# A change to a kernel

A Trainium2 kernel in raw Bass. Each change is traced through the code before it is run; then its result is given, and at the end why.

## The inputs

From the reference program:

~~~python
D_MODEL = 2048
BATCH = 1
SEQ = 256
DEPTH = 1
GRID_W = 64
N_META = 16
EPS = 1e-6
NEG_INF = -1e30
NA_HEADS = 8
NA_HEAD_DIM = 128
NA_WIN_ROWS = 8
NA_WIN_COLS = 16
NA_COL_BLOCK = 16
NA_KEY_COLS = NA_COL_BLOCK + NA_WIN_COLS
MLA_HEADS = 8
MLA_Q_RANK = 512
MLA_KV_RANK = 256
MLA_NOPE_DIM = 128
MLA_ROPE_DIM = 64
MLA_V_DIM = 128
MLA_QK_DIM = MLA_NOPE_DIM + MLA_ROPE_DIM
ROPE_THETA = 10000.0
Q_BLOCK = 128
D_FF = 5632
CONV_W = 3
NA_WIDTH = NA_HEADS * NA_HEAD_DIM
MLA_WIDTH = MLA_HEADS * MLA_V_DIM
D_MIX = NA_WIDTH + MLA_WIDTH
IN_COLS = 3 * NA_WIDTH + MLA_Q_RANK + MLA_KV_RANK + MLA_ROPE_DIM
IN_SPLITS = [NA_WIDTH, 2 * NA_WIDTH, 3 * NA_WIDTH, 3 * NA_WIDTH + MLA_Q_RANK, 3 * NA_WIDTH + MLA_Q_RANK + MLA_KV_RANK]
HEAD_DIM = 128
MOBA_HEADS = 8
MOBA_BLOCK = 256
MOBA_TOPK = 3
MOBA_Q_CHUNK = 32
SB_HEADS = 8
SB_Q_BLOCK = 128
POOL_WINDOWS = (2, 4, 8, 16)
POOL_GROUPS = len(POOL_WINDOWS)
POOL_GROUP = 256
POOL_WIDTH = POOL_GROUP * POOL_GROUPS
N_BRANCH = 3
def setup_inputs(seed=0):
    out = dict(first_inputs(seed))
    for name, value in second_inputs(seed + 1).items():
        if name != "x":
            out[name + "_2"] = value
    return out
def setup_inputs(seed=0):
    import zlib
    import numpy as np
    out = dict(_drawn_inputs(seed))
    spreads = {}
    factors = {'conv_b': 8.0,
     'norm_mix_2': 6.208,
     'norm_ffn_2': 17.829,
     'pool_scale_2': 8.0,
     'norm_final_2': 7.919,
     'rel_bias_2': 4.884}
    for name, (base, spread) in spreads.items():
        noise = np.random.default_rng([zlib.crc32(name.encode()), seed]).standard_normal(out[name].shape)
        drawn = base * np.exp(spread * noise) if base else spread * noise
        out[name] = __import__('jax').numpy.asarray(drawn.astype(out[name].dtype))
    for name, factor in factors.items():
        out[name] = (out[name] * factor).astype(out[name].dtype)
    return out
~~~

## The kernel

This version passes the check below. Parts that the changes do not touch are left out, as marked.

~~~python
from contextlib import ExitStack
import numpy as np
import concourse.bass as bass
from concourse import mybir
F32 = mybir.dt.float32
F32R = mybir.dt.float32r
ACT = mybir.ActivationFunctionType
ALU = mybir.AluOpType
AX_X = mybir.AxisListType.X
P = 128
D = 2048
DB = D // P
# ... lines 13 to 26 left out
FFB = FF // P
# ... lines 28 to 31 left out
NA_WIDE = 216
ROPE = 64
# ... lines 34 to 37 left out
GC = 512
CE = 1024
RING = 4
# ... lines 41 to 44 left out
CF = FFB // 2
# ... lines 46 to 61 left out
def chunks_behind(at, j=0):
    return at.n + j if isinstance(at, At) else at.i * at.chunks + (at.first.n + j)
def groups_behind(at, per, j=0):
# ... lines 65 to 75 left out
def build(nc, hT, wts, vecs, ident, ones, tril, triu, cos_sin, na_bias, moba_bias,
          inv_count, final_row, out):
    NCH = wts.shape[0]
    with ExitStack() as ctx:
        def sb(name, shape, dt=F32):
            return ctx.enter_context(nc.sbuf_tensor(name, shape, dt))
        def sem(name):
            return ctx.enter_context(nc.semaphore(name))
# ... lines 84 to 89 left out
        whi = sb("whi", [P, RING, CE], F32R)
        wlo = sb("wlo", [P, RING, CE], F32R)
# ... lines 92 to 106 left out
        def at(name, offset, shape, dt=F32):
# ... lines 108 to 153 left out
        bias = at("bias", 26112, [P, 3, NA_WIDE])
        bias2 = at("bias2", T0 + 4352, [P, 2, SEQ])
        acts = at("acts", 0, [P, 2, FFB, SEQ], F32R)
        acth, actl = acts[:, 0], acts[:, 1]
# ... lines 158 to 181 left out
        ms = at("ms", T0 - 4 * DB * SEQ, [P, 2, DB, SEQ], F32R)
        mh, ml = ms[:, 0], ms[:, 1]
        def over_x(name, offset, shape):
            return nc.alloc_sbuf_tensor_at(name, shape, F32, offset=x_base + 4 * offset)
        y = over_x("y", 0, [P, 2, D])
        gain_row = over_x("gain_row", 2 * D, [P, D])
        y_sq = over_x("y_sq", 3 * D, [P, 2, GC])
# ... lines 189 to 194 stand in the diff
        kpe_g = quad_b[0:ROPE, 3, :]
        raw_landed = [sem(f"raw_landed{s}") for s in range(RING)]
        hi_ready, lo_ready = sem("hi_ready"), sem("lo_ready")
        chunk_used = sem("chunk_used")
        block_done = sem("block_done")
        bank_free = sem("bank_free")
        group_out = sem("group_out")
        vec_landed, consts_landed, eps_ready = sem("vec_landed"), sem("consts_landed"), sem("eps_ready")
        gains_landed, ones_landed = sem("gains_landed"), sem("ones_landed")
        half_hi_ready = sem("half_hi_ready")
        pair_landed = [sem(f"pair_landed{b}") for b in range(DB // 2)]
        warm_ready = sem("warm_ready")
        cq_scaled = sem("cq_scaled")
        xh_ready = sem("xh_ready")
        sq_ready, sq_used = sem("sq_ready"), sem("sq_used")
        x_ready = sem("x_ready")
        ss_ready, ss_sum, rs_ready = sem("ss_ready"), sem("ss_sum"), sem("rs_ready")
        lat_hi, lat_ready, lat_sum, lat_rs = sem("lat_hi"), sem("lat_ready"), sem("lat_sum"), sem("lat_rs")
        lat_added = sem("lat_added")
        silu_in, silu_out = sem("silu_in"), sem("silu_out")
        act_hi, act_ready, act_turned = sem("act_hi"), sem("act_ready"), sem("act_turned")
        bias_landed, bias_free = sem("bias_landed"), sem("bias_free")
        tables_landed = sem("tables_landed")
        pool_step, pool_ready = sem("pool_step"), sem("pool_ready")
        tri_ready = sem("tri_ready")
        root_sum = sem("root_sum")
        yb_hi, yb_ready = sem("yb_hi"), sem("yb_ready")
# ... lines 222 to 227 stand in the diff
        SB = {s: sem(f"sb_{s}") for s in ("copy", "z", "zs", "ln", "sp", "sh", "sl", "cum", "u", "exp", "a", "pv", "out", "done")}
        class Att:
            def __init__(self, kind, rows, tiles, keys, key_rows, scale, sx, pt, vt, osq, small, ss, windows=None):
                self.sx, self.pt, self.vt, self.osq, self.small, self.ss = sx, pt, vt, osq, small, ss
                self.kind, self.rows, self.tiles, self.keys, self.scale = kind, rows, tiles, keys, scale
                self.nq = rows * tiles
                windows = windows or [(0, (t + 1) * rows if kind == "moba" else keys) for t in range(tiles)]
# ... lines 235 to 262 left out
        AT_IN2 = AT_DOWN.past(4 * CF, 4)
# ... lines 264 to 271 left out
        AT_END = AT_DOWN2.past(4 * CF, 4)
# ... lines 273 to 279 left out
        assert AT_END.n + RING == NCH
# ... lines 281 to 283 left out
            return ap.rearrange("p (r c) -> p c r", r=ROWS)
        def in_columns(ap):
            return ap.rearrange("p (c r) -> p c r", r=ROWS)
        def both_ends(ap):
            return ap.rearrange("p (b m) -> p b m", m=META)[:, ::NA_KEYS // META - 1, :]
        def twice(ap):
            return ap.unsqueeze(1).to_broadcast([P, 2, META])
        def flat(ap):
# ... lines 292 to 297 stand in the diff
            return acc[rows, ob, first:first + n].rearrange("p (a s) -> p s a", s=2)
        def pooled(g, ob):
            return aux[:, 2 * g + ob // 2, ob % 2 * SEQ:(ob % 2 + 1) * SEQ]
        def in_order(ap):
            return ap.rearrange("p (a s) -> p s a", s=2)
        def both_parts(ob):
            return acc[:, ob, 0:2 * SEQ].rearrange("p (k a s) -> p s a k", k=2, s=2)
        def weights_in_turn(ap):
            return ap.rearrange("p (s a) -> p a s", s=2)
# ... lines 307 to 309 left out
        def token_values(t):
            return acc[:, token_bank(t), 0:GC].rearrange("p (e d s) -> p s e d", s=2, e=2)
        def is_rope_keys(at, j):
            return isinstance(at, At) and at.n + j == KPE_CHUNK
        def rope_keys(slot):
            return raw[:, slot, :].rearrange("p (k c) -> p k c", c=ROPE)
        block = ctx.enter_context(nc.Block())
        @block.sync
        def _(sp):
            def load(n, slot):
                sp.dma_start(raw[:, slot, :], wts[bass.ds(n, 1)].rearrange("c p f -> p (c f)"))\
                    .then_inc(raw_landed[slot], 16)
            def load_pair(b):
                sp.dma_start(h[:, 2 * b:2 * b + 2, :], hT[:, 2 * b:2 * b + 2, :]).then_inc(pair_landed[b], 16)
            sp.dma_start(vec[:, 0:DB], vecs[:, 0:DB]).then_inc(gains_landed, 16)
# ... lines 325 to 334 left out
            sp.wait_ge(lo_ready, 1)
# ... lines 336 to 338 left out
            sp.wait_ge(lo_ready, 2)
            load(5, 1)
            sp.wait_ge(lo_ready, 3)
            load(6, 2)
            sp.dma_start(ones_s[:], ones).then_inc(ones_landed, 16)
            sp.wait_ge(lo_ready, 4)
            load(7, 3)
            sp.dma_start(vec[:, DB:NVEC], vecs[:, DB:NVEC]).then_inc(vec_landed, 16)
            for dst, src in ((ident_s[:], ident), (tab[:, 0:2, :], cos_sin)):
                sp.dma_start(dst, src).then_inc(consts_landed, 16)
            with sp.Fori(2, NCH // RING) as i:
# ... lines 350 to 360 stand in the diff
            pool.dma_start(triu_s[:], triu).then_inc(tables_landed, 16)
            pool.dma_start(invc[:], inv_count).then_inc(tables_landed, 16)
            pool.wait_ge(chunk_used, AT_QKV.n)
            pool.sem_inc(bias_free, 1)
            with pool.Fori(0, HEADS) as i:
                pool.wait_ge(bias_free, i + 1)
                pool.dma_start(bias[0:QR], na_bias[bass.ds(i, 1)].rearrange("h q t k -> (h q) t k"))\
                    .then_inc(bias_landed, 16)
            pool.wait_ge(chunk_used, AT_IN2.n + 1)
# ... lines 370 to 383 left out
            for g, w in enumerate(WINDOWS):
                u = qkvu[:, 6 * HEADS + 2 * g:6 * HEADS + 2 * g + 2, :]
                src, step = u, 1
                while step < w:
                    dst = pool_b[:] if step in (2, 8) else pool_a[:]
                    then(pool.tensor_copy(dst[:, :, 0:step], src[:, :, 0:step]))
                    then(pool.tensor_tensor(dst[:, :, step:SEQ], src[:, :, step:SEQ], src[:, :, 0:SEQ - step], ALU.add))
# ... lines 391 to 399 left out
            pool.wait_ge(chunk_used, AT_DOWN2.n)
            pool.dma_start(gain_row[:], final_row).then_inc(row_landed, 16)
        @block.scalar
        def _(act):
            def high_part(at, j):
                j += AHEAD
                act.wait_ge(raw_landed[slot_of(at, j)], loads_of_slot(at, j) * 16)
                if not (isinstance(at, At) and at.n + j < RING):
                    act.wait_ge(chunk_used, chunks_behind(at, j - RING + 1))
                if is_rope_keys(at, j):
                    act.activation(kpe_w[:, :, 0:ROPE], rope_keys(slot_of(at, j)), ACT.Copy).then_inc(hi_ready, 1)
                    return
                act.activation(whi[:, slot_of(at, j), :], raw[:, slot_of(at, j), :], ACT.Copy).then_inc(hi_ready, 1)
# ... lines 413 to 415 left out
            def inv_rms(dst, src, n_features, wait, wait_n, done):
                act.wait_ge(wait, wait_n)
                act.activation(dst, src, ACT.Ln, scale=1.0 / n_features, bias=eps_s[:, 0:1])
                act.drain()
                act.activation(dst, dst, ACT.Exp, scale=-0.5).then_inc(done, 1)
            def residual(at, b0, gain, cols, dst_cols, chunks, evicted, done=2):
# ... lines 422 to 424 left out
                for ob in range(4):
                    act.activation(xh[:, bass.ds(b0 + ob, 1), dst_cols], h[:, bass.ds(b0 + ob, 1), cols],
                                   ACT.Copy, scale=vec[:, bass.ds(b0 + (VEC[gain] + ob), 1)]).then_inc(xh_ready, 1)
                n = cols.stop - cols.start
                act.activation(quad_b[:, :, 0:n], h[:, bass.ds(b0, 4), cols], ACT.Square).then_inc(sq_ready, 1)
            def exponentials(a, hd):
                act.wait_ge(a.s["sx"], hd + 1)
                src = aux if a is MLA else a.sx
                for t in range(a.tiles):
                    n = a.spans[t]
                    last = act.activation(a.sx[0:a.rows, t, 0:n], src[0:a.rows, t, 0:n], ACT.Exp,
                                          bias=a.small[0:a.rows, 0, t:t + 1], scale=1.0,
                                          accum_out=a.small[0:a.rows, 1, t:t + 1])
                last.then_inc(a.s["exp"], 1)
            def copy_transposed(a, hd):
                act.wait_ge(a.s["pt"], hd + 1)
                r = a.kt[0][2]
                if a is not MOBA:
                    act.activation(a.pt[0:r, 0:2, 0:a.nq], aux[0:r, 0:2, 0:a.nq], ACT.Copy).then_inc(a.s["ptc"], 1)
# ... lines 444 to 447 left out
            def copy_values_transposed(a):
                r, r2 = a.kt[0][2], a.kt[2][2]
                if a is NA:
                    act.activation(flat(a.vt), aux[:, 3, 0:3 * P], ACT.Copy).then_inc(a.s["vt"], 1)
                    return
                act.activation(flat(a.vt[0:r, 0:2, :]), aux[0:r, 3, 0:2 * P], ACT.Copy)
                act.activation(a.vt[0:r2, 2, :], aux[0:r2, 3, 2 * P:3 * P], ACT.Copy).then_inc(a.s["vt"], 1)
            def outputs(a, hd, dst, gain):
# ... lines 456 to 462 left out
                act.activation(a.osq[:], aux[:, 3, 0:NQ], ACT.Square).then_inc(a.s["out"], 1)
            def mla_squares(hd):
                if hd == 0:
                    act.wait_ge(bank_free, 4 + 4 * (AT_KVUP.g + 1))
                act.activation(sq2[:, 0, :], flat(qnope[:, bass.ds(hd, 1), :]), ACT.Square)
                act.activation(sq2[:, 1, :], flat(knope[:, bass.ds(hd, 1), :]), ACT.Square).then_inc(MLA.s["sqn"], 1)
                if hd == 0:
                    act.wait_ge(bank_free, 4 + 4 * (AT_KVUP.g + 3))
# ... lines 471 to 481 left out
            def na_squares(hd):
                act.wait_ge(bank_free, 4 + 4 * (AT_QKV.g + 3 * (hd // 4) + 2))
                act.activation(sq2_na[:], qkv[:, 0:2 * HEADS, :].rearrange("p (s e) n -> p s e n", e=HEADS)
                               [:, :, hd, :], ACT.Square).then_inc(NA.s["sq"], 1)
            def na_values(hd):
                act.wait_ge(bank_free, 4 + 4 * (AT_QKV.g + 3 * (hd // 4) + 3))
                v = qkv[:, 2 * HEADS + hd, :]
                act.activation(in_columns(vc_na[:, META:L]), by_column(v[:, META:L]), ACT.Copy)
                act.activation(both_ends(vc_na[:, 0:NA_KEYS]), twice(v[:, 0:META]), ACT.Copy).then_inc(NA.s["vc"], 1)
# ... lines 491 to 501 left out
            def squares_of(q):
                act.activation(squares[:, 4 * q:4 * q + 4, :], h[:, 4 * q:4 * q + 4, :], ACT.Square).then_inc(sq_ready, 1)
# ... lines 504 to 521 left out
            for ob in range(4):
                if ob < 3:
                    act.wait_ge(block_done, ob + 1)
                else:
                    act.wait_ge(chunk_used, CD)
                act.activation(halves(quad_a[:, ob, Q0:L]), bank(ob, NQ), ACT.Copy).then_inc(bank_free, 1)
            high_part(AT_CKV, 0)
            inv_rms(rstd[:], aux[:, 3, 0:L], D, ss_sum, 1, rs_ready)
            def latent(at, k0, blocks, gain, c0):
                act.wait_ge(bank_free, groups_behind(at, 4, 4 + 4))
# ... lines 532 to 660 left out
            for k in range(3):
# ... lines 662 to 673 left out
                act.activation(quad_b[:, :, 0:SEQ], h[:, 4 * k:4 * k + 4, META:L], ACT.Square).then_inc(sq_ready, 1)
# ... lines 675 to 686 left out
            def values_by_token(at, dst):
                act.wait_ge(block_done, groups_behind(at, 3, 1))
                for t in range(2):
                    if t == 1:
                        act.wait_ge(chunk_used, chunks_behind(at, CD))
                    act.activation(dst[:, :, t * P:(t + 1) * P].rearrange("p (s e) d -> p s e d", e=2), token_values(t),
                                   ACT.Copy, scale=roots[:, t:t + 1]).then_inc(bank_free, 2)
# ... lines 694 to 698 left out
            def moba_head(at, i, by_token):
# ... lines 700 to 702 left out
                for j in range(CD):
# ... lines 704 to 708 left out
                    elif j == 5:
                        act.wait_ge(MOBA.s["pv"], i + 1)
                        act.activation(flat(yah[:, bass.ds(i, 1), :]), aux[:, 3, 0:SEQ], ACT.Copy).then_inc(MOBA.s["out"], 1)
# ... lines 712 to 716 left out
            def gates_by_token(at, func=ACT.Sigmoid):
                act.wait_ge(bank_free, groups_behind(at, 4, 4))
                act.wait_ge(block_done, groups_behind(at, 3, 1))
                for t in range(2):
                    if t == 1:
                        act.wait_ge(chunk_used, chunks_behind(at, CD))
                    act.activation(gate_s[:, t, :], acc[:, t, 0:GC], func, scale=roots[:, t:t + 1])\
                        .then_inc(bank_free, 2)
# ... lines 725 to 727 left out
            act.activation(tril_r[:], tril_s[:], ACT.Copy).then_inc(tri_ready, 1)
            with act.Fori(0, 4) as i:
                at = Turn(AT_MERGEA, i, CD + CH, 2)
                for j in range(CD + CH):
# ... lines 732 to 738 left out
                    if step == 0:
                        act.wait_ge(SB["zs"], hd + 1)
                        act.activation(sbl[:], sbz[:], ACT.Abs)
                        act.drain()
                        act.activation(sbl[:], sbl[:], ACT.Exp, scale=-1.0)
                        act.drain()
                        act.activation(sbl[:], sbl[:], ACT.Ln, bias=1.0).then_inc(SB["ln"], 1)
# ... lines 746 to 748 left out
                    elif step == 5:
                        act.wait_ge(SB["pv"], hd + 1)
                        act.activation(flat(ych[:, bass.ds(hd, 1), :]), aux[:, 3, 0:SEQ], ACT.Copy).then_inc(SB["out"], 1)
# ... lines 752 to 754 left out
                    if j in (2, CD):
                        act.wait_ge(SB["sp"], hd + 1)
                        act.activation(sbsh[:], sbs[:], ACT.Copy).then_inc(SB["sh"], 1)
# ... lines 758 to 770 left out
            for g in range(2):
                high_part(AT_MERGEB, g)
                act.wait_ge(chunk_used, AT_POOL.n + g + 1)
                for ob in range(4):
                    k = VEC["pool_scale"] + 4 * g + ob
                    last = act.activation(halves(ybh[:, 4 * g + ob, :]), in_order(pooled(g, ob)), ACT.Copy, scale=vec[:, k:k + 1])
# ... lines 777 to 779 left out
            with act.Fori(0, 3) as i:
# ... lines 781 to 783 left out
                act.activation(mh[:, bass.ds(i * 4, 4), :], turned[:], ACT.Copy).then_inc(m_hi, 1)
# ... lines 785 to 787 left out
            for b in range(2):
                last = act.activation(mh[:, 12 + 2 * b:14 + 2 * b, :].rearrange("p e n -> p (e n)"), aux[:, b, 0:2 * SEQ], ACT.Copy)
# ... lines 790 to 799 left out
            def turned_high(i):
                act.wait_ge(act_turned, i + 1)
                act.activation(acth[:, bass.ds(i * 4, 4), :], turned[:], ACT.Copy).then_inc(act_hi, 1)
# ... lines 803 to 813 left out
            def square_sums(t, k):
                act.wait_ge(bank_free, 4 + 4 * (AT_DOWN2.g + k) + 2 * (t + 1))
                return act.activation(y_sq[:, t, :], y[:, t, k * GC:(k + 1) * GC], ACT.Square, accum_out=sq_sums[:, t, k:k + 1])
            for k in range(4):
                at = AT_DOWN2.past(k * CF, k)
                if k:
                    high_parts(at, 3)
                    for t in range(2):
                        last = square_sums(t, k - 1)
                    last.then_inc(y_squared, 1)
                if k == 0:
# ... lines 825 to 842 stand in the diff
                j += AHEAD
                dve.wait_ge(hi_ready, chunks_behind(at, j + 1))
                if is_rope_keys(at, j):
                    dve.tensor_tensor(kpe_w[:, :, ROPE:2 * ROPE], rope_keys(slot_of(at, j)),
                                      kpe_w[:, :, 0:ROPE].bitcast(F32), ALU.subtract).then_inc(lo_ready, 1)
                    return
                dve.tensor_tensor(wlo[:, slot_of(at, j), :], raw[:, slot_of(at, j), :],
                                  whi[:, slot_of(at, j), :].bitcast(F32), ALU.subtract).then_inc(lo_ready, 1)
# ... lines 851 to 853 left out
            def wait_block(at, chunks, k):
                if k < 3:
                    dve.wait_ge(block_done, groups_behind(at, 3, k + 1))
                else:
                    dve.wait_ge(chunk_used, chunks_behind(at, chunks))
            def times_rms(at, chunks, dst, cols, scale=None, order=range(4)):
                scale = rstd if scale is None else scale
                n = cols.stop - cols.start
                for k, ob in enumerate(order):
                    wait_block(at, chunks, k)
                    dve.tensor_tensor(halves(dst(ob)), bank(ob, n), halves(scale[:, cols]), ALU.mult)\
                        .then_inc(bank_free, 1)
            def sum_parts(at, chunks, dst, ahead=None):
                for ob in range(4):
                    wait_block(at, chunks, ob)
                    dve.tensor_reduce(halves(flat(dst[:, ob:ob + 1, :])), both_parts(ob), AX_X, ALU.add)\
                        .then_inc(bank_free, 1)
                if ahead:
                    low_part(*ahead)
                dve.drain()
# ... lines 874 to 885 left out
            def add_squares(n):
                for half in (2, 1):
                    dve.tensor_tensor(quad_b[:, 0:half, 0:n], quad_b[:, 0:half, 0:n], quad_b[:, half:2 * half, 0:n], ALU.add)
                    dve.drain()
                return dve.tensor_tensor(ss[:, L - n:L], ss[:, L - n:L], quad_b[:, 0, 0:n], ALU.add)
            def residual(at, b0, chunks, gain, cols, dst_cols, xh0, sq0, scale=None, done=2):
                low_parts(at, chunks - (scale is not None), done)
                n = cols.stop - cols.start
                following = shifted(at, chunks, 1)
                if scale is not None:
                    for ob in range(4):
# ... lines 897 to 899 left out
                        dve.tensor_tensor(halves(quad_a[:, ob, 0:n]), bank(ob, n), halves(scale[:, 0:n]), ALU.mult)\
                            .then_inc(bank_free, 1)
                    low_part(following, 0)
                    dve.drain()
# ... lines 904 to 906 left out
                dve.tensor_tensor(hq, hq, quad_a[:, :, 0:n], ALU.add).then_inc(group_out, 1)
# ... lines 908 to 916 left out
            def scaled_scores(a, hd, bias=None, bias_ready=None):
# ... lines 918 to 928 left out
                dve.drain()
# ... lines 930 to 932 left out
            def probabilities(a, hd):
# ... lines 934 to 936 left out
                dve.drain()
# ... lines 938 to 945 left out
            def outputs(a, hd, hi, lo, gain):
# ... lines 947 to 956 left out
                dve.tensor_tensor(a.ss[:, Q0:L], a.ss[:, Q0:L], a.osq[:], ALU.add).then_inc(a.s["done"], 1)
            def rotate(dst, src, step):
                if step != 1:
                    dve.drain()
# ... lines 961 to 974 left out
            def add_query_rope_squares(hd):
                dve.wait_ge(MLA.s["sq"], hd + 1)
                dve.tensor_tensor(sq2[0:ROPE, 0, :], sq2[0:ROPE, 0, :], sqr[:], ALU.add).then_inc(MLA.s["sqa"], 1)
# ... lines 978 to 985 left out
            def mla_rope_normed(hd):
                dve.tensor_tensor(krt[:], kpe, sq2[0:ROPE, 1, :], ALU.mult)
                dve.drain()
# ... lines 989 to 1010 left out
            dve.drain()
            dve.sem_inc(bank_free, 4)
# ... lines 1013 to 1016 left out
            def fold_squares(pair):
# ... lines 1018 to 1020 left out
                dve.drain()
# ... lines 1022 to 1107 left out
            for j in range(6 * CD):
# ... lines 1109 to 1113 left out
                def evict_group():
                    if j % CD == CD - 1:
                        half, part = divmod(j // CD, 3)
                        c0 = 0 if part else Q0
# ... lines 1118 to 1320 left out
            def branch_by_token(gate_at, dst):
                at = shifted(gate_at, CD, 1)
                for t in range(2):
                    if t == 0:
                        dve.wait_ge(block_done, groups_behind(at, 3, 1))
                    else:
                        dve.wait_ge(chunk_used, chunks_behind(at, CH))
                    dve.wait_ge(bank_free, groups_behind(gate_at, 4, 4 + 2 * (t + 1)))
                    dve.tensor_tensor(dst(t), acc[:, 2 + t, 0:GC], gate_s[:, t, :], ALU.mult).then_inc(bank_free, 2)
# ... lines 1330 to 1335 left out
            with dve.Fori(0, 4) as i:
                start = Turn(AT_MERGEA, i, CD + CH, 2)
                for j in range(CD + CH):
# ... lines 1339 to 1346 left out
                    elif step == 1:
                        dve.wait_ge(SB["ln"], hd + 1)
                        dve.scalar_tensor_tensor(sbs[:], sbz[:], 0.0, sbl[:], ALU.max, ALU.add)
                        dve.drain()
                        for c in (0, 2 * P):
                            last = dve.tensor_tensor(sbs[:, c:c + P], sbs[:, c:c + P], triu_s[:], ALU.mult)
                        last.then_inc(SB["sp"], 1)
                        dve.scalar_tensor_tensor(sbz[:], sbz[:], 0.0, sbl[:], ALU.min, ALU.subtract)
                        dve.drain()
# ... lines 1356 to 1367 left out
            def merge_group(at, i, dst):
# ... lines 1369 to 1371 left out
                dve.drain()
# ... lines 1373 to 1391 left out
            with dve.Fori(0, 3) as i:
                at = Turn(AT_MERGEB.past(CD + CH, 2), i, CD + CH, 2)
                dve.drain()
# ... lines 1395 to 1416 left out
            def products_by_token(at):
# ... lines 1418 to 1420 left out
                for t in range(2):
                    if t == 0:
                        dve.wait_ge(block_done, groups_behind(up, 3, 1))
                    else:
                        dve.wait_ge(chunk_used, chunks_behind(up, CD))
                    dve.wait_ge(bank_free, groups_behind(at, 4, 4 + 2 * (t + 1)))
                    dve.scalar_tensor_tensor(gated[:, t, :], acc[:, 2 + t, 0:GC], roots[:, t:t + 1], gate_s[:, t, :],
                                             ALU.mult, ALU.mult).then_inc(bank_free, 2)
                low_part(following, 1)
                dve.drain()
            def turned_parts(at, i):
# ... lines 1432 to 1438 left out
                dve.tensor_tensor(actl[:, bass.ds(i * 4, 4), :], turned[:], acth[:, bass.ds(i * 4, 4), :].bitcast(F32),
# ... lines 1440 to 1451 left out
            def add_product(k, t):
                at = AT_DOWN2.past(k * CF, k)
                if t == 0:
                    dve.wait_ge(block_done, groups_behind(at, 3, 1))
                else:
                    dve.wait_ge(chunk_used, chunks_behind(at, CF))
                yk = halves(y[:, t, k * GC:(k + 1) * GC])
                dve.tensor_tensor(yk, in_order(acc[:, 2 * t + k % 2, 0:GC]), yk, ALU.add).then_inc(bank_free, 2)
            def times_g(k):
                dve.wait_ge(y_squared, k + 1)
                yk = y[:, :, k * GC:(k + 1) * GC]
                return dve.tensor_tensor(yk, yk, gain_row[:, k * GC:(k + 1) * GC].unsqueeze(1).to_broadcast([P, 2, GC]), ALU.mult)
            for k in range(4):
                at = AT_DOWN2.past(k * CF, k)
                for j in range(0 if k else 6, CF if k < 3 else CF - AHEAD):
                    if k or j >= CD:
                        low_part(at, j)
                    if k and j == 0:
                        dve.drain()
                        for t in range(2):
                            add_product(k - 1, t)
                    if k and j == 19:
                        if k == 1:
                            dve.wait_ge(row_landed, 16)
                        last = times_g(k - 1)
                        if k < 3:
                            last.then_inc(y_times_g, 1)
                    first = 3 if k else 6
                    if first <= j < first + 16:
                        turn_h(k, j - first)
# ... lines 1482 to 1494 stand in the diff
                slot = slot_of(at, j)
                pe.wait_ge(lo_ready, chunks_behind(at, j + 1))
                for ob in range(4):
                    if halfway and ob == 2:
                        halfway()
                    if j == 0:
                        pe.wait_ge(bank_free, groups_behind(at, 4, ob + 1))
                    for t in range(2):
                        c = t * GC + ob * P
                        kt = 2 * j + t
                        def low():
                            return pe.matmul(acc[:, ob, 0:SEQ], wlo[:, slot, c:c + P], x_hi(kt), start=False, stop=False)
                        def high(first, final):
                            return pe.matmul(acc[:, ob, 0:2 * SEQ], whi[:, slot, c:c + P], x(kt), start=first, stop=final)
# ... lines 1509 to 1516 left out
                last.then_inc(chunk_used, 1)
            def token_chunk(at, j, chunks, x, pair=None, halfway=None, free=(0, None)):
                slot = slot_of(at, j)
                pe.wait_ge(lo_ready, chunks_behind(at, j + 1))
                for t in range(2):
                    if halfway and t == 1:
                        halfway()
                    if j == 0 and pair is None:
                        pe.wait_ge(bank_free, groups_behind(at, 4, token_bank(t) + 1))
                    elif j == 0 and free[t] is not None:
                        pe.wait_ge(bank_free, groups_behind(at, 4, free[t]))
                    dst = acc[:, token_bank(t) if pair is None else 2 * pair + t, 0:GC]
                    cols = slice(t * P, (t + 1) * P)
                    for k in range(2):
                        kt = 2 * j + k
                        hi, lo = (weights_in_turn(w[:, slot, k * GC:(k + 1) * GC]) for w in (whi, wlo))
                        pe.matmul(dst, x[:, 0, kt, cols], hi, start=kt == 0, stop=False)
                        pe.matmul(dst, x[:, 1, kt, cols], hi, start=False, stop=False)
                        last = pe.matmul(dst, x[:, 0, kt, cols], lo, start=False, stop=kt == 2 * chunks - 1)
                    if j == chunks - 1 and t == 0:
                        last.then_inc(block_done, 3)
                last.then_inc(chunk_used, 1)
            def chunk(at, j, chunks, x_hi, x_lo, n, blocks=4, width=P, row=GC, per_chunk=2, halfway=None, last_order=None):
                slot = slot_of(at, j)
                pe.wait_ge(lo_ready, chunks_behind(at, j + 1))
                for k, ob in enumerate(last_order if last_order and j == chunks - 1 else range(blocks)):
                    if halfway and ob == 2:
                        halfway()
                    if j == 0:
                        pe.wait_ge(bank_free, groups_behind(at, 4, ob + 1))
                    dst = acc[:, ob, 0:n]
                    for t in range(per_chunk):
                        c = t * row + ob * width
                        hi, lo = whi[:, slot, c:c + width], wlo[:, slot, c:c + width]
# ... lines 1551 to 1556 left out
                last.then_inc(chunk_used, 1)
# ... lines 1558 to 1607 left out
            def both(t, first=0):
                cols = slice(first, first + SEQ)
# ... lines 1610 to 1615 left out
            def by_pass(j):
                slot, x_hi, x_lo = j % RING, xtail(xh), xtail(xl)
# ... lines 1618 to 1625 left out
                if j < 2:
                    pe.wait_ge(half_hi_ready, j + 1)
                    if j == 0:
                        pe.wait_ge(bank_free, 4)
# ... lines 1630 to 1633 left out
                if j < CD - 1:
                    one_pass(whi, x_lo, (0, 1))
                    pe.wait_ge(lo_ready, j + 1)
                    one_pass(wlo, x_hi, (0, 1)).then_inc(chunk_used, 1)
# ... lines 1638 to 1642 left out
                last.then_inc(chunk_used, 1)
# ... lines 1644 to 1654 left out
            pe.wait_ge(bank_free, groups_behind(AT_CKV, 4, 4))
# ... lines 1656 to 1662 left out
            last.then_inc(chunk_used, 1)
# ... lines 1664 to 1815 left out
            pe.wait_ge(bank_free, 4 * AT_MERGEA.g + 1)
            with pe.Fori(0, 4) as i:
                start = Turn(AT_MERGEA, i, CD + CH, 2)
                for j in range(CD + CH):
# ... lines 1820 to 1838 left out
                    elif j == 3:
                        cumulate()
                    elif step == 5:
# ... lines 1842 to 1845 left out
            def merge(start, ys, ready):
                with pe.Fori(0, 4) as i:
# ... lines 1848 to 1850 left out
                    pe.wait_ge(*ready)
# ... lines 1852 to 1855 left out
            for g in range(2):
                at = AT_POOL.past(g, 0)
                slot = slot_of(at, 0)
                pe.wait_ge(lo_ready, at.n + 1)
                for ob in range(4):
                    for t in range(2):
                        c = (ob // 2) * 512 + t * 256 + (ob % 2) * P
                        b = 4 * g + 2 * (ob // 2) + t
                        hi, lo = whi[:, slot, c:c + P], wlo[:, slot, c:c + P]
                        pe.matmul(pooled(g, ob), hi, in_turn(ph[:, b, :]), start=t == 0, stop=False)
                        pe.matmul(pooled(g, ob), hi, in_turn(pl[:, b, :]), start=False, stop=False)
                        last = pe.matmul(pooled(g, ob), lo, in_turn(ph[:, b, :]), start=False, stop=t == 1)
                last.then_inc(chunk_used, 1)
# ... lines 1869 to 1885 left out
                token_chunk(AT_FFN2, j, CD, xs, 0, free=(1, 2))
                if j == CD - 2:
                    token_roots()
            for j in range(CD):
                token_chunk(AT_FFN2.past(CD, 1), j, CD, xs, 1)
            with pe.Fori(1, 11) as i:
                at = Turn(AT_FFN2, i, 2 * CD, 2)
                for j in range(CD):
# ... lines 1894 to 1911 stand in the diff
                at = AT_DOWN2.past(k * CF, k)
                together = CF if k < 3 else CF - RING
                for j in range(together):
                    if k == 0 and j in (0, CF - 2):
                        pe.wait_ge(act_ready, 21 + (j > 0))
                    pe.wait_ge(lo_ready, at.n + j + 1)
                    for t in range(2):
# ... lines 1919 to 1928 stand in the diff
    part = w[:, c0:c1]
    if c1 - c0 < width:
        part = np.concatenate([part, np.zeros((w.shape[0], width - (c1 - c0)), w.dtype)], axis=1)
    n = w.shape[0] // (rows * P)
    return part.reshape(n, rows, P, width).transpose(0, 2, 1, 3).reshape(n, P, rows * width)
def _rows_by_column(w):
    m = np.arange(GC)
# ... lines 1936 to 1944 left out
def _layout(inputs):
# ... lines 1946 to 1949 left out
    def groups(w, lo=0, hi=None):
        for c in range(lo, w.shape[1] if hi is None else hi, GC):
# ... lines 1952 to 1964 left out
    for c in range(0, HEADS * P, GC):
        for part in range(3):
            groups(w_in, part * HEADS * P + c, part * HEADS * P + c + GC)
# ... lines 1968 to 1978 left out
    for c in range(0, D, GC):
# ... lines 1980 to 1999 left out
    cols = dict(
# ... lines 2001 to 2028 left out
def _constants():
    f4 = np.float32
    i = np.arange(P)
    half = ROPE // 2
# ... lines 2033 to 2056 left out
~~~

## The check

Each version is built for the chip and then run in the instruction-level simulator with its race detector on. The run must end, and the outputs must be finite and agree with the reference within bounds. A version can fail by a data race, a semaphore race, a deadlock, NaN or inf, wrong values, a read of memory that it has not written, or a refusal by the build. The simulator fills memory that was never written with NaN and refuses most reads of bytes that still belong to an earlier tile.

## Change 1, to the kernel above

~~~diff
--- before.py
+++ after.py
@@ -189,6 +189,8 @@
         sq_sums = over_x("sq_sums", 3 * D + 2 * GC, [P, 2, 4])
         sums_3 = over_x("sums_3", 3 * D + 2 * GC + 8, [P, 2])
         y_root = over_x("y_root", 3 * D + 2 * GC + 16, [P, 2])
+        half_sums = over_x("half_sums", 3 * D + 2 * GC + 24, [P, 2])
+        y_last = over_x("y_last", 3 * D + 2 * GC + 32, [P, GC])
         acc = ctx.enter_context(nc.psum_tensor("acc", [P, 4, 512], F32))
         aux = ctx.enter_context(nc.psum_tensor("aux", [P, 4, 512], F32))
         cos_s, sin_s, kpe, kpe_sq = (tab[:, k, :] for k in range(4))
@@ -222,6 +224,7 @@
         m_sum, m_hi, m_ready = sem("m_sum"), sem("m_hi"), sem("m_ready")
         last_sum, last_turned = sem("last_sum"), sem("last_turned")
         row_landed, y_squared, y_times_g = sem("row_landed"), sem("y_squared"), sem("y_times_g")
+        half_done, half_added, half_squared = sem("half_done"), sem("half_added"), sem("half_squared")
         root_out, out_act, out_dve, stored = sem("root_out"), sem("out_act"), sem("out_dve"), sem("stored")
         STEPS = ("sqn", "sq", "sqa", "vc", "sums", "rs", "qk", "rt", "rh", "rl", "vtp", "vt", "scores", "sx", "exp", "p", "pt", "ptc", "ptd", "pv", "out", "done")
         S = {k: {s: sem(f"{k}_{s}") for s in STEPS} for k in ("na", "mla", "moba")}
@@ -292,6 +295,8 @@
             return ap.rearrange("p e n -> p (e n)")
         def in_turn(ap):
             return ap.rearrange("p (s a) -> p a s", s=2)
+        def half_of(ap, half):
+            return halves(ap)[:, :, half * (GC // 4):(half + 1) * (GC // 4)]
         def halves(ap):
             return ap.rearrange("p (s a) -> p s a", s=2)
         def bank(ob, n, rows=slice(0, P), first=0):
@@ -350,11 +355,16 @@
                 for s in range(RING):
                     sp.wait_ge(lo_ready, i * RING + (s + 1 - RING))
                     load(i * RING + s, s)
-            for t in range(2):
-                for ready, n, k in ((out_act, 1, 0), (out_dve, 1, 3), (out_act, 2, 1), (out_dve, 2, 2)):
-                    sp.wait_ge(ready, 2 * t + n)
-                    sp.dma_start(out[t, :, k * GC:(k + 1) * GC], y[:, t, k * GC:(k + 1) * GC]).then_inc(stored, 16)
-            sp.wait_ge(stored, 8 * 16)
+            def store(t, source, c0, c1, ready, n):
+                sp.wait_ge(ready, n)
+                sp.dma_start(out[t, :, c0:c1], source).then_inc(stored, 16)
+            for ready, n, k in ((out_act, 1, 0), (out_dve, 1, 3), (out_act, 2, 1), (out_dve, 2, 2)):
+                store(0, y[:, 0, k * GC:(k + 1) * GC], k * GC, (k + 1) * GC, ready, n)
+            store(1, y[:, 1, 2 * GC:2 * GC + GC // 2], 2 * GC, 2 * GC + GC // 2, out_dve, 3)
+            store(1, y[:, 1, 0:GC], 0, GC, out_act, 3)
+            store(1, y[:, 1, 2 * GC + GC // 2:3 * GC], 2 * GC + GC // 2, 3 * GC, out_dve, 4)
+            store(1, y_last[:], 3 * GC, 4 * GC, out_dve, 5)
+            sp.wait_ge(stored, 9 * 16)
         @block.gpsimd
         def _(pool):
             pool.wait_ge(lo_ready, CD)
@@ -825,18 +835,32 @@
                     high_parts(at, CD, 2)
                     turned_high(10)
                 high_parts(at, CF if k < 3 else CF - AHEAD, 3 if k else CD)
-            for t in range(2):
-                square_sums(t, 3)
-                if t == 0:
-                    act.wait_ge(y_times_g, 3)
+            def root_of(t, sums):
                 act.drain()
-                act.activation(y_root[:, t:t + 1], sq_sums[:, t, 3:4], ACT.Ln, scale=1.0 / D, bias=sums_3[:, t:t + 1])
+                act.activation(y_root[:, t:t + 1], sums, ACT.Ln, scale=1.0 / D, bias=sums_3[:, t:t + 1])
                 act.drain()
                 act.activation(y_root[:, t:t + 1], y_root[:, t:t + 1], ACT.Exp, scale=-0.5).then_inc(root_out, 1)
                 act.drain()
-                for k in range(2):
-                    yk = y[:, t, k * GC:(k + 1) * GC]
-                    act.activation(yk, yk, ACT.Copy, scale=y_root[:, t:t + 1]).then_inc(out_act, 1)
+            def scaled(t, k):
+                yk = y[:, t, k * GC:(k + 1) * GC]
+                return act.activation(yk, yk, ACT.Copy, scale=y_root[:, t:t + 1]).then_inc(out_act, 1)
+            square_sums(0, 3)
+            act.wait_ge(y_times_g, 3)
+            root_of(0, sq_sums[:, 0, 3:4])
+            scaled(0, 0)
+            scaled(0, 1)
+            for half in range(2):
+                act.wait_ge(half_added, half + 1)
+                last = act.activation(half_of(y_sq[:, 1, :], half), half_of(y[:, 1, 3 * GC:4 * GC], half), ACT.Square,
+                                      accum_out=half_sums[:, half:half + 1])
+                if half == 0:
+                    last.then_inc(half_squared, 1)
+            act.wait_ge(y_times_g, 4)
+            root_of(1, half_sums[:, 1:2])
+            scaled(1, 0)
+            scaled(1, 1)
+            act.wait_ge(out_act, 4)
+            act.dma_start(out[1, :, GC:2 * GC], y[:, 1, GC:2 * GC]).then_inc(stored, 16)
         @block.vector
         def _(dve):
             def low_part(at, j):
@@ -1482,13 +1506,30 @@
             dve.tensor_reduce(sums_3[:], sq_sums[:, :, 0:3], AX_X, ALU.add)
             dve.drain()
             dve.tensor_scalar(sums_3[:], sums_3[:], 1.0 / D, EPS, ALU.mult, ALU.add).then_inc(y_times_g, 1)
-            for t in range(2):
-                add_product(3, t)
-                dve.wait_ge(root_out, t + 1)
-                y3, y2 = y[:, t, 3 * GC:4 * GC], y[:, t, 2 * GC:3 * GC]
-                dve.scalar_tensor_tensor(y3, y3, y_root[:, t:t + 1], gain_row[:, 3 * GC:4 * GC], ALU.mult, ALU.mult)\
-                    .then_inc(out_dve, 1)
-                dve.tensor_scalar(y2, y2, y_root[:, t:t + 1], None, ALU.mult).then_inc(out_dve, 1)
+            add_product(3, 0)
+            dve.wait_ge(root_out, 1)
+            y3, y2 = y[:, 0, 3 * GC:4 * GC], y[:, 0, 2 * GC:3 * GC]
+            dve.scalar_tensor_tensor(y3, y3, y_root[:, 0:1], gain_row[:, 3 * GC:4 * GC], ALU.mult, ALU.mult)\
+                .then_inc(out_dve, 1)
+            dve.tensor_scalar(y2, y2, y_root[:, 0:1], None, ALU.mult).then_inc(out_dve, 1)
+            y3, y2 = y[:, 1, 3 * GC:4 * GC], y[:, 1, 2 * GC:3 * GC]
+            for half in range(2):
+                if half == 0:
+                    dve.wait_ge(half_done, 1)
+                else:
+                    dve.wait_ge(chunk_used, AT_END.n)
+                yh = half_of(y3, 1) if half else halves(y3)
+                dve.tensor_tensor(yh, in_order(acc[:, 2, 0:GC // 2] if half else acc[:, 3, 0:GC]), yh, ALU.add).then_inc(half_added, 1)
+                if half == 0:
+                    dve.wait_ge(half_squared, 1)
+                    dve.scalar_tensor_tensor(sums_3[:, 1:2], half_sums[:, 0:1], 1.0 / D, sums_3[:, 1:2], ALU.mult, ALU.add)\
+                        .then_inc(y_times_g, 1)
+            dve.drain()
+            dve.tensor_tensor(y_last[:], y3, gain_row[:, 3 * GC:4 * GC], ALU.mult)
+            dve.drain()
+            dve.wait_ge(root_out, 2)
+            for part in (y2[:, 0:GC // 2], y2[:, GC // 2:GC], y_last[:]):
+                dve.tensor_scalar(part, part, y_root[:, 1:2], None, ALU.mult).then_inc(out_dve, 1)
         @block.tensor
         def _(pe):
             def wide_chunk(at, j, chunks, x, x_hi, halfway=None):
@@ -1894,18 +1935,22 @@
                     token_chunk(at, j, CD, xs, 0)
                 for j in range(CD):
                     token_chunk(shifted(at, CD, 1), j, CD, xs, 1)
-            def down_tile(at, k, j, t):
+            def down_tile(at, k, j, t, half=None):
                 slot = slot_of(at, j)
-                dst = acc[:, 2 * t + k % 2, 0:GC]
+                a0, a1 = (0, GC // 2) if half is None else (half * (GC // 4), (half + 1) * (GC // 4))
+                dst = acc[:, 2, 0:GC // 2] if half == 1 else acc[:, 2 * t + k % 2, 2 * a0:2 * a1]
                 cols = slice(t * P, (t + 1) * P)
                 for n in range(2):
                     kt = 2 * j + n
-                    hi, lo = (weights_in_turn(w[:, slot, n * GC:(n + 1) * GC]) for w in (whi, wlo))
-                    pe.matmul(dst, acth[:, kt, cols], hi, start=kt == 0, stop=False)
+                    hi, lo = (weights_in_turn(w[:, slot, n * GC:(n + 1) * GC])[:, a0:a1, :] for w in (whi, wlo))
+                    pe.matmul(dst, acth[:, kt, cols], hi, start=kt == (2 * (CF - RING) if half == 1 else 0), stop=False)
                     pe.matmul(dst, actl[:, kt, cols], hi, start=False, stop=False)
                     last = pe.matmul(dst, acth[:, kt, cols], lo, start=False, stop=kt == 2 * CF - 1)
                 if j == CF - 1 and t == 0:
                     last.then_inc(block_done, 3)
+                elif half == 0:
+                    if j == CF - 1:
+                        last.then_inc(half_done, 1)
                 elif t == 1:
                     last.then_inc(chunk_used, 1)
             for k in range(4):
@@ -1919,10 +1964,12 @@
                         if j == 0:
                             pe.wait_ge(bank_free, 4 * at.g + (2 * t if k == 0 else 0))
                         down_tile(at, k, j, t)
-                for t in range(2):
+                for t, half in ((0, None), (1, 0), (1, 1)):
+                    if half == 1 and together < CF:
+                        pe.wait_ge(bank_free, 4 * at.g + 4)
                     for j in range(together, CF):
                         pe.wait_ge(lo_ready, at.n + j + 1)
-                        down_tile(at, k, j, t)
+                        down_tile(at, k, j, t, half)
 def _blocks(a, n):
     return np.ascontiguousarray(np.asarray(a).reshape(n, P).T)
 def _chunks(w, c0, c1, rows=2, width=GC):
~~~

### Trace

1. The hunks in order.
   - Two tensors over x: `half_sums` at element 3D+2GC+24, `y_last` at 3D+2GC+32.
   - Three semaphores: `half_done`, `half_added`, `half_squared`.
   - `half_of`, a slice of each s-half.
   - The sync engine's store list: four stores for t=0, four for t=1, final wait 9*16.
   - The scalar engine's tail: `root_of`, `scaled`, squares by half for t=1, and a DMA of `out[1, :, GC:2 * GC]`.
   - The vector engine's tail: `add_product(3, 1)` replaced by two adds, a change of `sums_3[:, 1:2]`, and `y_last`.
   - `down_tile` gains `half`, with bank 2 as target for half 1.
   - The closing loop of the tensor engine becomes three passes with a wait on `bank_free`.

2. Space over x. D=2048 and GC=512, so y covers 0..4095, `gain_row` 4096..6143 and `y_sq` 6144..7167. `sq_sums` covers 7168..7175, `sums_3` 7176..7177, `y_root` 7184..7185, `half_sums` 7192..7193 and `y_last` 7200..7711. None overlap. The declaration of x is left out. Its parts are used as xh and xl with 16 blocks of at least SEQ=256 columns, so two parts hold at least 8192 elements, and 7712 fits within that. The matmuls that read x precede the down phase, and both new tensors are first written behind its semaphores.

3. `down_tile` for k=3. CF=22, RING=4, so together=18. For j=0..17 both t run with half None: a0,a1=(0,256), dst `acc[:, 1, 0:512]` for t=0 and `acc[:, 3, 0:512]` for t=1, start at kt=0. Then t=0 finishes j=18..21. Half 0 runs j=18..21 with a=0..127 into `acc[:, 3, 0:256]`; `weights_in_turn` gives columns 2a+s, so 2*a0:2*a1 = 0:256 is the right range. Half 1 runs a=128..255 into `acc[:, 2, 0:256]` with start at kt == 36, which is 2*18 and the first of j=18. The product shape is 128*2=256 against 256. Bank 3 columns 256:512 therefore hold chunks 0..17 of half 1, and bank 2 holds chunks 18..21.

4. Does the vector engine put these together properly? Half 0 adds `in_order(acc[:, 3, 0:GC])`, shape [P,2,256], to all of `halves(y3)`. This completes half 0 and adds the first 18 chunks of half 1. Half 1 adds `in_order(acc[:, 2, 0:GC // 2])`, [P,2,128], to `half_of(y3, 1)`, also [P,2,128]. Every contribution is counted once.

5. Accumulation bits. The start at kt=36 clears the bits of bank 2 only; the Trainium skill's PSUM page limits the zero region to the bank and quadrants written. Bank 3 gets no start after kt=0 and keeps its bits, so half 0 goes on adding. Columns 256:512 of bank 3 never see stop=True. That page says the last flag has no observable effect on hardware, and that hardware allows a synchronised read of a partial sum, so the values read there are right.

6. Is bank 2 free at kt=36? Its last tenant is k=2, t=1 (2*1+0=2). By `square_sums`, eviction of group k up to t gives 4+4*(g+k)+2*(t+1). For k=2, t=1 that is 4+4*(AT_DOWN2.g+2)+4 = 4*at.g+4 with at.g=AT_DOWN2.g+3. The new wait is exactly `4 * at.g + 4`. The vector engine issues those adds at k=3, j=0, and needs nothing from half 1 to reach them. For k<3, together=CF, so the wait is skipped and the three passes are empty.

7. Bank collision. While `add_product(3, 0)` reads bank 1 after block_done, the tensor engine writes banks 3 or 2. While half 0's add reads bank 3 after `half_done`, only bank 2 is written. Bank 2 is read after `chunk_used` reaches `AT_END.n`. No shared bank at any moment.

8. Counts of `chunk_used`. For half None with t=1, 18 increments. Half 0 goes to the `elif half == 0` branch and increments only `half_done`, at j=21. Half 1 gives four more through `elif t == 1`: 22 in total, as `AT_END` expects. The slots of chunks 18..21 are held until their third use, and the scalar engine prepares no later chunk. High part 21 needs `chunk_used` at.n+18, which the together loop supplies.

9. Can the tail lock? Vector: y_times_g 3, add_product(3,0), waits root_out 1; half_done; half_added 1; waits half_squared 1; y_times_g 4; chunk_used; half_added 2; waits root_out 2. Scalar: bank_free for (0,3), y_times_g 3, root_out 1, half_added 1, half_squared 1, half_added 2, y_times_g 4, root_out 2. Each wait is preceded on the other side by its increment; no cycle. The `bank_free` increments of the removed `add_product(3, 1)` were awaited by `square_sums(1, 3)`, which is gone too.

10. Same-engine hazards. `sums_3` was written by the tensor_scalar carrying y_times_g 3; its later read follows root_out 1, which depends on that increment. The half 1 add rereads y3 after the half 0 add; half_squared depends on half_added 1, so it is ordered. `y_last` is computed after a drain and scaled after another. Could the scalar engine still read y3 then? It only reads, and the vector engine writes `y_last`, so no conflict exists. `root_of` drains before Ln, between Ln and Exp, and before the copies. `y_sq[:, 1]` halves are disjoint, and earlier writes to it lie behind those drains.

11. Norm for t=1. `sums_3[:, 1]` = first three quarters/D+EPS + half_sums0/D; Ln takes half_sums1 times 1/D plus that bias. All 2048 columns are counted. `sums_3[:, 0:1]`, read in `root_of(0)`, is not touched by the later update.

12. Stores. out_dve: 1,2 for t=0, then 3 (y2 first 256 columns), 4 (second), 5 (`y_last`). The stores wait 3, 4, 5 for those sources. out_act 3 covers columns 0:512 and 4 covers 512:1024, which the scalar queue sends after `act.wait_ge(out_act, 4)`. Output columns are complete. DMAs: 4+4+1=9, and the only wait on `stored` is the full 144, so mixed queues cannot satisfy it early. The skill's DMA page warns about intermediate counts on a shared semaphore; none is used.

13. Operands: each vector instruction has at most one PSUM input; matmul outputs stay in one bank; the accumulator outputs are fp32 [P,1] in SBUF. These are legal.

14. Forecast: a pass. The riskiest new access is the start at kt=36 into bank 2, closed by `pe.wait_ge(bank_free, 4 * at.g + 4)`; next is the read of bank 3 with half its columns unstopped, which `half_done` orders. A small remainder covers the unseen x declaration and builder checks.

Verdict before the run: it passes the check (chance of passing: 88 in 100).

### Result

The version passed the check. It also gave the right result on a Trainium2 chip.

## Why change 1 passed

A near version failed with a data race:

~~~text
RaceCondition: Single-core race (core 0)
READ(y_last_113) without proper synchronization with prior op WRITE(y_last_113) which is DVE instruction #2547, but this READ is only synchronized with DVE instructions through #2546.
Prior Instruction I-6512 : DVE TensorTensor out=[dt.float32@y_last_113_set:[[512, 128], [1, 512]]] in=[dt.float32@y_106_set+3584:[[4096, 128], [1, 512]], dt.float32@gain_row_107_set+1536:[[2048, 128], [1, 512]]] op=AluOpType.mult 
[cut]
~~~

From that version to this one:

~~~diff
--- before.py
+++ after.py
@@ -860,4 +860,5 @@
             scaled(1, 0)
             scaled(1, 1)
+            act.wait_ge(out_act, 4)
             act.dma_start(out[1, :, GC:2 * GC], y[:, 1, GC:2 * GC]).then_inc(stored, 16)
         @block.vector
@@ -1526,4 +1527,5 @@
             dve.drain()
             dve.tensor_tensor(y_last[:], y3, gain_row[:, 3 * GC:4 * GC], ALU.mult)
+            dve.drain()
             dve.wait_ge(root_out, 2)
             for part in (y2[:, 0:GC // 2], y2[:, GC // 2:GC], y_last[:]):
~~~

The easiest place to break is the new buffer `y_last`. The vector engine writes it with `dve.tensor_tensor(y_last[:], y3, ...)` and reads it again as the third `part` of the closing `dve.tensor_scalar` loop. The second `dve.drain()`, just after that write, orders the two.

`dve.wait_ge(root_out, 2)` cannot do so: the scalar engine's second root depends on `half_added` 2 and `y_times_g` 4, both incremented before `y_last` is written.

The near version lacked that drain. Its message names DVE TensorTensor #2547 as the writer of `y_last`, and says the read is synchronized only through #2546. The reader is not printed; it is likely that `tensor_scalar`. The deciding rule is the checker's, from the message: queue order alone does not order a same-engine write and read. The Trainium skill's VectorE page also says its automatic DRAIN does not make this safe, though one intervening op removed staleness in its measurements. Two y2 scalings intervene here, so harm on a chip is unclear and not run.

The near version also lacked `act.wait_ge(out_act, 4)`, which holds the scalar engine's DMA until `scaled(1, 1)` completes. Its message does not report that pair.

In bank 2, `pe.wait_ge(bank_free, 4 * at.g + 4)` orders the new start behind the k=2 eviction.

The trace in hindsight. The forecast was right. Step 10 decided it: "`y_last` is computed after a drain and scaled after another" names the line that the near version lacked, though not what happens without it. Step 12 names the other restored line, `act.wait_ge(out_act, 4)`. The recount of bank 2's threshold (4g+16 on both sides), of nine stores and of 22 `chunk_used` increments agrees. 

Step 2 rested on the left-out declaration of x and on its inferred size of at least 8192 elements; the result agrees with the fit. The pass, with the chip's right result, settles for this kernel the doubt about reading bank 3 with a stop on its lower columns only.

To carry over. When a tail gains a buffer that one engine writes and soon rereads or sends by DMA, check that a drain or a wait on the writer's own increment stands between; a wait on another engine counts only if its increment depends on that write.
